# A change to a kernel

A Trainium2 kernel in Tile. Each change is traced through the code before it is run; then its result is given, and at the end why.

## The inputs

From the reference program:

~~~python
D_MODEL = 1024
BATCH = 1
SEQ = 2048
DEPTH = 1
D_MIX = 2 * D_MODEL
D_ATT = D_MIX // 2
ATT_HEAD_DIM = 64
ATT_HEADS = D_ATT // ATT_HEAD_DIM
ATT_STEPS = 128
DILATIONS = (1, 4, 16)
D_SSM = D_MIX - D_ATT
SSM_HEAD_DIM = 64
SSM_HEADS = D_SSM // SSM_HEAD_DIM
SSM_GROUPS = 2
SSM_STATE = 128
CONV_WIDTH = 4
CHUNK = 128
D_CONV = D_SSM + 2 * SSM_GROUPS * SSM_STATE
D_IN_PROJ = 4 * D_ATT + D_SSM + D_CONV + SSM_HEADS
SPLITS = (D_ATT, 2 * D_ATT, 3 * D_ATT, 4 * D_ATT, 4 * D_ATT + D_SSM, 4 * D_ATT + D_SSM + D_CONV)
NORM_EPS = 1e-5
kernel_name = 'hybrid_dilated_attn_ssd_block'
_drawn_inputs = setup_inputs
def setup_inputs(seed: int = 0) -> dict:
    key = jax.random.key(seed)
    ks = jax.random.split(key, 14)
    beta = (8.0 * DEPTH) ** -0.25
    f32 = jnp.float32
    x = jax.random.normal(ks[0], (BATCH, SEQ, D_MODEL), f32)
    col_scale = np.ones((D_IN_PROJ,), np.float32)
    col_scale[2 * D_ATT:3 * D_ATT] = beta
    col_scale[4 * D_ATT + D_SSM:4 * D_ATT + 2 * D_SSM] = beta
    w_in = jax.random.normal(ks[1], (DEPTH, D_MODEL, D_IN_PROJ), f32) * (D_MODEL ** -0.5) * jnp.asarray(col_scale)
    conv_w = jax.random.normal(ks[2], (DEPTH, CONV_WIDTH, D_CONV), f32) * (CONV_WIDTH ** -0.5)
    conv_b = 0.02 * jax.random.normal(ks[3], (DEPTH, D_CONV), f32)
    dt0 = jnp.exp(jax.random.uniform(ks[4], (DEPTH, SSM_HEADS), f32, math.log(1e-3), math.log(1e-1)))
    dt_bias = dt0 + jnp.log(-jnp.expm1(-dt0))
    a_log = jnp.log(jax.random.uniform(ks[5], (DEPTH, SSM_HEADS), f32, 1.0, 16.0))
    d_skip = 1.0 + 0.1 * jax.random.normal(ks[6], (DEPTH, SSM_HEADS), f32)
    att_norm_g = 1.0 + 0.1 * jax.random.normal(ks[7], (DEPTH, D_ATT), f32)
    ssm_norm_g = 1.0 + 0.1 * jax.random.normal(ks[8], (DEPTH, D_SSM), f32)
    w_out = jax.random.normal(ks[9], (DEPTH, D_MIX, D_MODEL), f32) * (D_MIX ** -0.5) * beta
    ln_g = 1.0 + 0.1 * jax.random.normal(ks[10], (DEPTH, D_MODEL), f32)
    ln_b = 0.02 * jax.random.normal(ks[11], (DEPTH, D_MODEL), f32)
    return {'x': x, 'w_in': w_in, 'conv_w': conv_w, 'conv_b': conv_b, 'dt_bias': dt_bias,
            'a_log': a_log, 'd_skip': d_skip, 'att_norm_g': att_norm_g, 'ssm_norm_g': ssm_norm_g,
            'w_out': w_out, 'ln_g': ln_g, 'ln_b': ln_b}
def setup_inputs(seed=0):
    import zlib
    import numpy as np
    out = dict(_drawn_inputs(seed))
    spreads = {}
    factors = {'conv_b': 3.806, 'ln_b': 2.849, 'd_skip': 2.683}
    for name, (base, spread) in spreads.items():
        noise = np.random.default_rng([zlib.crc32(name.encode()), seed]).standard_normal(out[name].shape)
        drawn = base * np.exp(spread * noise) if base else spread * noise
        out[name] = __import__('jax').numpy.asarray(drawn.astype(out[name].dtype))
    for name, factor in factors.items():
        out[name] = (out[name] * factor).astype(out[name].dtype)
    return out
~~~

## The kernel

This version passes the check below. Parts that the changes do not touch are left out, as marked.

~~~python
from contextlib import ExitStack
import numpy as np
import concourse.bass as bass
import concourse.tile as tile
from concourse import mybir
from concourse._compat import with_exitstack
F32 = mybir.dt.float32
F32R = mybir.dt.float32r
AF = mybir.ActivationFunctionType
OP = mybir.AluOpType
PSUM = bass.MemoryType.PSUM
DRAM = bass.MemoryType.DRAM
S = 2048
D = 1024
NR = 16
NJ = 128
BIG = 1.0e30
EPS = 1e-5
RR = [4 * (r % 4) + r // 4 for r in range(NR)]
# ... lines 20 to 22 left out
def hybrid_layer(ctx, tc, xb, xc, w52, wv, wdt, convw, convb, dtb, alog, dskp, gcol, wout,
                 lng, lnb, tabs, cst, out):
    nc = tc.nc
    def dap(t, off, ap):
        return bass.AP(tensor=t.tensor, offset=t.offset + off, ap=ap)
# ... lines 28 to 32 left out
    d_q = [dtile(f"d_q{i}", [128, S]) for i in range(8)]
    d_k = [dtile(f"d_k{i}", [128, S]) for i in range(8)]
    d_za = [dtile(f"d_za{i}", [128, S]) for i in range(8)]
# ... lines 36 to 46 left out
    d_ua = dtile("d_ua", [16, 128, 7, 128])
    d_st = [dtile(f"d_st{i}", [3, 4, S]) for i in range(8)]
    d_wd = [dtile(f"d_wd{i}", [3, 2, S]) for i in range(8)]
# ... lines 50 to 56 left out
    with ExitStack() as c1:
# ... lines 58 to 61 left out
        def home(nm, x, dt=F32R):
            return tp.tile([128, 4, 512], dt, name=f"T{nm}{x}")
        wp = c1.enter_context(tc.tile_pool(name="wp", bufs=1, reuse_waits="tile"))
# ... lines 65 to 70 left out
        def flush():
            while later.get(count[0]):
                later[count[0]].pop(0)()
            count[0] += 1
        class Tokens:
# ... lines 76 to 86 left out
            def load(self, nm, queue, ks=(0, 1, 2, 3), n=4):
                src = xb[self.p, self.BLOCK[nm]]
                few = nm == "R12" and not self.wide
# ... lines 90 to 93 left out
                elif ks[0] == 0:
                    self.r[nm] = home(*self.place[nm], F32)
                for k in ks[::n]:
                    t = self.r["X"][k] if few else self.r[nm][:, k:k + n].rearrange("p k t -> p (k t)")
                    queue.dma_start(t, src[:, 512 * k:512 * (k + n)])
            def at(self, nm, s):
                return self.r["X"][s.start] if nm == "X" else self.r[nm][:, s]
            def minus(self, o, a, b, ks, place=None):
                if place and ks[0] == 0:
                    self.r[o] = home(*place, F32)
                for s in self.cut(ks, (o, a, b)):
                    x, y, z = [self.at(n, s) if n == "X" else self.at(n, s) for n in (o, a, b)]
# ... lines 106 to 108 left out
            def split(self, nm, src, ks):
                if ks[0] == 0:
                    T[nm] = [home(nm, x) for x in "hl"]
                for s in self.cut(ks, (src,)):
                    h, l, r = T[nm][0][:, s], T[nm][1][:, s], self.at(src, s)
                    if src == "X":
                        h, l = h[:, 0], l[:, 0]
                    nc.scalar.copy(h, r)
# ... lines 117 to 126 left out
            def step(self, n, ks=(0, 1, 2, 3)):
                f, *a = self.steps[n]
                place = a.pop() if isinstance(a[-1], tuple) else None
# ... lines 130 to 133 left out
        def column_load(q, ct0, ct1, queue, part=False):
            def load(nm, ct, h):
                q[nm] = wp.tile([128, 4, 128], F32, name="wr", bufs=7)
                queue.dma_start(q[nm], w52[ct][:, 4 * h:4 * h + 4, :])
            def first():
                if not part:
# ... lines 140 to 142 left out
            return steps if part else steps + [lambda: load("A21", ct1, 0)]
        def wide_load(q, s, pool):
            def load(nm, queue, ks=(0, 1, 2, 3)):
                ci, kh = int(nm[1]) - 1, int(nm[2]) - 1
                if ks[0] == 0:
                    q[nm] = pool.tile([128, 4, 256], F32, name=nm) if nm != "A12" else wp.tile([128, 4, 256], F32, name="w4")
                a, b = ks[0], ks[-1] + 1
                queue.dma_start(q[nm][:, a:b].rearrange("p k c -> p (k c)"), wv[s, ci, kh][:, 256 * a:256 * b])
# ... lines 151 to 168 left out
        def column_side(W, q, save, low=nc.gpsimd):
            tt = lambda o, a, b, op=OP.subtract: nc.vector.tensor_tensor(q[o], q[a], q[b], op=op)
            def two(i, nm, ks=(0, 1, 2, 3)):
                s = slice(ks[0], ks[-1] + 1)
                h, l, r = W[i][:, 0, s], W[i][:, 1, s], q[nm][:, s]
                nc.scalar.copy(h, r)
# ... lines 175 to 177 left out
            def sums():
                tt("S1", "A21", "A22", OP.add)
# ... lines 180 to 186 left out
        def column_reload(W, u, q):
            def step(i):
# ... lines 189 to 191 left out
                else:
                    nm = {0: "A11", 2: "A12", 5: "A22"}[i]
                    nc.scalar.copy(t[:, 0], q[nm])
                    nc.gpsimd.tensor_tensor(t[:, 1], q[nm], t[:, 0].bitcast(F32), op=OP.subtract)
# ... lines 196 to 200 left out
        def keep(ps):
            e = ev.tile([128, 512], F32, name="ev")
            nc.scalar.copy(e, ps)
            return e
        def products(W, fin, to=None):
            def mm(ps, i, start=True):
# ... lines 207 to 214 left out
            def put(ci, q, a, e, op=OP.add):
                if to:
                    v = lambda x: x.rearrange("p (s j) -> p s j", j=NJ)
# ... lines 218 to 222 left out
            mm(pa, 0)
            p1 = keep(pa)
            flush()
            mm(pc, 1)
            p5 = keep(pc)
            flush()
            mm(pb, 2)
            put(0, 0, pb, p1)
            flush()
            mm(pa, 3, False)
            u2 = keep(pa)
            flush()
            mm(pc, 4, False)
            put(0, 1, pc, u2)
            flush()
            mm(pd, 5)
            p4 = keep(pd)
            flush()
            mm(pa, 6, False)
# ... lines 242 to 244 left out
        def wide_products(W, fin, ramp=False, more=lambda nm: None):
            def mm(ps, i, start=True):
# ... lines 247 to 250 left out
                for r, k in order:
                    o, t = ps[r // 2][:, 256 * (r % 2):256 * (r % 2) + 256], slice(r * NJ, r * NJ + NJ)
# ... lines 253 to 257 left out
            def put(ci, q, a, e, op=OP.add):
# ... lines 259 to 264 left out
            def first():
                p5.extend(both(mm(pc, 1)))
                more("T1")
                flush()
            def second():
                put(0, 0, mm([ss.tile([128, 512], F32, name="ss") for _ in range(2)], 2), p1)
# ... lines 271 to 273 left out
            p1 = both(mm(pa, 0))
# ... lines 275 to 278 left out
            mm(pa, 3, False)
# ... lines 280 to 282 left out
            mm(pc, 4, False)
# ... lines 284 to 286 left out
            mm(pd, 5)
            p4 = both(pd)
            flush()
            mm(pa, 6, False)
# ... lines 291 to 293 left out
        def fin_v(s, p):
            def f(ci, q, b, e):
                for x in range(2):
                    nc.sync.dma_start(dap(d_v[0], 4 * (8 * p + 4 * q + 2 * b + x) * D + 512 * s + 256 * ci,
                                          [[64 * D, 32], [D, 4], [1, 256]]), e[:, 256 * x:256 * x + 256])
            return f
        def steps_of(p, pool, wd):
            banks = {0: pp.tile([128, 512], F32, name="pp")}
            e = pool.tile([128, 512], F32, name="de")
            def sums(nm):
                c, a, x = {"B11": (0, 0, 0), "T1": (1, 0, None), "B21": (0, 1, 1), "B22": (1, 1, 2)}[nm]
# ... lines 305 to 307 left out
                for k in range(4):
                    for j, w in ((0, 32), (1, 16)):
                        nc.tensor.matmul(ps[0:w, :], wd[:, k + 4 * a, 0:w], T[nm][j][:, k],
                                         start=(a == k == j == 0), stop=(k == 3 and j == 1), skip_group_check=True)
                if x is not None:
                    nc.scalar.copy(e[32 * x:32 * x + 32], ps[0:32])
            def turn():
                ps = ss.tile([128, 512], F32, name="ss")
                for r in range(4):
                    nc.tensor.transpose(ps[:, 96 * r:96 * r + 96], e[0:96, r * NJ:r * NJ + NJ], ident[0:96, 0:96])
                y = pool.tile([128, 3, 4, 32], F32, name="dt4")
                nc.scalar.copy(y, ps[:, 0:384].rearrange("p (r x c) -> p x r c", x=3, r=4))
                add = lambda o, a, b: nc.vector.tensor_tensor(o, a, b, op=OP.add)
                z = y[:, :, :, 0:16]
                add(z, z, y[:, :, :, 16:32])
                add(z[:, 2], z[:, 2], z[:, 0])
                nc.sync.dma_start(d_dt[:, 8 * p:8 * p + 8].rearrange("p (x r) c -> p x r c", x=2), z[:, 1:3])
            return sums, turn
        def split_w(e, hf, raw, t):
            g = gc[:, e:e + 1]
            nc.scalar.activation(t[:, 0], raw, AF.Copy, scale=g)
            nc.vector.scalar_tensor_tensor(t[:, 1], raw, g, t[:, 0].bitcast(F32), op0=OP.mult, op1=OP.subtract)
# ... lines 330 to 335 left out
        def fin_z(p, i):
            def f(ci, q, e):
                nc.scalar.activation(e, e, AF.Silu)
                s = 512 * (2 * p + q)
                nc.sync.dma_start(d_za[i + ci][:, s:s + 512], e)
# ... lines 341 to 346 left out
        def fin_zs(p, i):
            t = cp.tile([128, 16, 2, 8, 8], F32, name="ez", bufs=1)
            def f(ci, q, e):
                nc.scalar.activation(t[:, :, ci, 4 * q:4 * q + 4].rearrange("p n r j -> p r n j"),
                                     e.rearrange("p (r n j) -> p r n j", r=4, j=8), AF.Silu)
                if (ci, q) == (1, 0):
                    nc.sync.dma_start(dap(d_zs[i // 4], 256 * p + i % 4 * 64,
# ... lines 354 to 360 left out
        def conv_tile(i, U):
            u = cp.tile([128, 19, NJ], F32, name="U", bufs=2)
            for tb in range(2):
                nc.gpsimd.dma_start(u[:, 3 + tb:19:4, :], d_cu[i][:, tb].rearrange("p (s j) -> p s j", j=NJ))
            nc.gpsimd.dma_start(u[:, 0, 1:NJ], d_cu[i][:, 1, 3 * NJ:4 * NJ - 1])
            nc.gpsimd.memset(u[:, 0:3, 0:1], 0.0)
            U.append(u)
        def conv_fin(i, U):
            def f(ci, q, e):
                nc.vector.tensor_copy(U[ci][:, 1 + q, 1:NJ], U[ci][:, 17 + q, 0:NJ - 1])
# ... lines 371 to 374 left out
        def conv_steps(U, i):
# ... lines 376 to 380 left out
            def tap(c, j):
                nc.vector.scalar_tensor_tensor(acc[c], U[:, 4 * c + j:4 * c + j + 4, :].rearrange("p s j -> p (s j)"),
                                               cw[:, i, j:j + 1], acc[c], op0=OP.mult, op1=OP.add)
            def last(c):
                if c == 0:
                    out.append(cp.tile([128, 16, NR, 8], F32, name="co", bufs=1))
# ... lines 387 to 393 left out
                if i < 8:
                    t = d_xs[i // 4]
                    nc.sync.dma_start(dap(t, (i % 4) * 128, [[512, 128], [128 * 512, 16], [1, 128]]), o2)
                else:
                    t = d_bc[i % 2]
                    nc.sync.dma_start(dap(t, ((i - 8) // 2) * 128, [[4096, 128], [256, 16], [1, 128]]), o2)
            steps = []
            for c in range(4):
# ... lines 402 to 405 left out
                steps.append((2 + (3 * c + 2) // 2, lambda c=c: last(c)))
            return steps
        def decays(dp):
# ... lines 409 to 415 left out
            bb = lambda a: a[:, None, :].to_broadcast([128, 16, 16])
            v3 = lambda a: a.rearrange("p (n h) -> p n h", h=16)
            xr = dp.tile([128, 16, 16], F32, name="xr")
            for r in range(NR):
                nc.sync.dma_start(xr[8 * r:8 * r + 8], dap(d_dt, r * 16, [[256, 8], [2048, 16], [1, 16]]))
            yield
            nc.vector.tensor_tensor(xr, xr, bb(dtbt), op=OP.add)
# ... lines 423 to 426 left out
            nc.vector.tensor_scalar(z, u, 2.0, None, op0=OP.add)
            nc.vector.reciprocal(z, z)
            nc.vector.tensor_tensor(z, z, u, op=OP.mult)
            yield
            z2 = dp.tile([128, 16, 16], F32, name="z2")
            nc.vector.tensor_tensor(z2, z, z, op=OP.mult)
            h = dp.tile([128, 16, 16], F32, name="h")
            nc.vector.tensor_scalar(h, z2, 2.0 / 17, 2.0 / 15, op0=OP.mult, op1=OP.add)
            for m in (13, 11, 9, 7, 5, 3, 1):
                nc.vector.tensor_tensor(h, h, z2, op=OP.mult)
                nc.vector.tensor_scalar(h, h, 2.0 / m, None, op0=OP.add)
                if m in (11, 7, 3):
                    yield
            nc.vector.tensor_tensor(h, h, z, op=OP.mult)
            nc.vector.tensor_scalar(xr, xr, 0.0, None, op0=OP.max)
            nc.vector.tensor_tensor(dts, xr, h, op=OP.add)
            yield
            nc.scalar.activation(al, al, AF.Exp)
            nc.vector.tensor_scalar(al, al, -1.0, None, op0=OP.mult)
            adt = dp.tile([128, 16, 16], F32, name="adt")
            nc.vector.tensor_tensor(adt, dts, bb(al), op=OP.mult)
# ... lines 448 to 464 left out
            nc.sync.dma_start(dap(d_cs, 0, [[128, 128], [128 * 128, 2], [1, 128]]), cst2)
        def copy_v(s, b):
            o = (b % 4 * 512 + b // 4 * 16) * D + 512 * s
            nc.gpsimd.dma_start(dap(d_v[1], b * 128 * D + 512 * s, [[16 * D, 8], [D, 16], [1, 512]]),
                                dap(d_v[0], o, [[64 * D, 8], [D, 16], [1, 512]]))
        b64 = lambda a, n, g: a[:, n, 8 * g:8 * g + 8][:, :, None].to_broadcast([128, 8, 64])
# ... lines 471 to 479 left out
        def ssd_decay(A):
            n, g = A["n"], A["g"]
            A["csb"] = csb = sd.tile([128, 8, 128], F32, name="csb", bufs=1)
            nc.scalar.dma_start(csb, dap(d_cs, (n * 16 + g * 8) * 128, [[0, 128], [128, 8], [1, 128]]))
        def ssd1(A):
# ... lines 485 to 489 left out
            nc.vector.tensor_tensor(h64(xdt), h64(px), b64(dts, n, g), op=OP.mult)
# ... lines 491 to 493 left out
            if n < 15:
                A["bs"] = bs = [sd.tile([128, 128], F32R, name=f"bs{p}", bufs=b) for p, b in (("h", 2), ("l", 1))]
                nc.scalar.copy(bs[0], pb[:, 0:128])
                A["xde"] = xde = sd.tile([128, 512], F32, name="xde")
                nc.gpsimd.tensor_tensor(h64(xde), h64(xdt), b64(een, n, g), op=OP.mult)
# ... lines 499 to 502 left out
        def ssd2(A):
            n, g, csb, mt, pb = [A[k] for k in ("n", "g", "csb", "mt", "pb")]
            nc.scalar.activation(mt, mt, AF.Exp, scale=-1.0)
            nc.vector.tensor_tensor(pb[:, 256:384], pb[:, 128:256], tri, op=OP.mult)
            if n < 15:
                nc.vector.tensor_tensor(A["bs"][1], pb[:, 0:128], A["bs"][0].bitcast(F32), op=OP.subtract)
            nc.vector.tensor_tensor(mt, mt, pb[:, 256:384][:, None, :].to_broadcast([128, 8, 128]), op=OP.mult)
            if n < 15:
                A["xds"] = xds = [sd.tile([128, 512], F32R, name=f"xde{p}") for p in "hl"]
                nc.scalar.copy(xds[0], A["xde"])
# ... lines 513 to 518 left out
        def ssd3(A):
            g = A["g"]
            A["xd"] = xd = sd.tile([128, 4, 128], F32, name="xd")
            A["zt"] = zt = sd.tile([128, 2, 4, 64], F32, name="zt", bufs=1)
            nc.scalar.dma_start(zt, d_zs[g][A["n"]])
        def ssd4(A):
            n, g, xdt, mt, xd = [A[k] for k in ("n", "g", "xdt", "mt", "xd")]
            if n:
# ... lines 527 to 531 left out
                nc.vector.tensor_tensor(y, v4(po), y, op=OP.mult)
                if n < 15:
                    nc.gpsimd.tensor_tensor(h64(H[g]), h64(H[g]), b64(dec, n, g), op=OP.mult)
# ... lines 535 to 539 left out
            for c in range(4):
                nc.vector.scalar_tensor_tensor(xd[:, c], A["xs"][:, c], dsk[:, 4 * g + c:4 * g + c + 1],
                                               pd[:, 128 * c:128 * c + 128], op0=OP.mult, op1=OP.add)
            if n:
                nc.gpsimd.tensor_tensor(xd, xd, y, op=OP.add)
        def ssd5(A):
            n, g, xd, zt = [A[k] for k in ("n", "g", "xd", "zt")]
            if n < 15:
# ... lines 548 to 551 left out
                if n:
                    nc.vector.tensor_tensor(H[g], H[g], pst, op=OP.add)
# ... lines 554 to 556 left out
            nc.vector.tensor_tensor(yz, yz, zt.rearrange("p h c l -> p c h l"), op=OP.mult)
# ... lines 558 to 572 left out
        def ssd_plan():
            nonlocal sd, H
            cps.close()
            sd = c1.enter_context(tc.tile_pool(name="sd", bufs=1, side="right", reuse_waits="tile"))
# ... lines 577 to 579 left out
            for i, at in enumerate(spots):
                n0 = at - count[0]
# ... lines 582 to 592 left out
        def ask(m, n, queue):
# ... lines 594 to 596 left out
            if kind == "v":
                if n == 1 and ph == 1 and i == 1:
                    f = wide_load(Q.setdefault(m + 1, {}), i, vr)
                    for t, nm in ((0, "A11"), (0, "A21"), (1, "A22"), (1, "A12")):
                        after(t, lambda nm=nm: f(nm, queue))
# ... lines 602 to 606 left out
            for t, f in zip(times, column_load(Q.setdefault(m + n, {}), ct, ct + 1, queue, ph == 2)):
# ... lines 608 to 628 left out
        E = mybir.EngineType
        cps, sub = ExitStack(), ExitStack()
        cp = cps.enter_context(tc.tile_pool(name="cpa", bufs=1, side="right", reuse_waits="tile"))
        with tc.manual_schedule(engines={E.PE, E.DVE, E.Activation, E.Pool}):
# ... lines 633 to 659 left out
            nc.scalar.copy(wdr[:, :, 0:16], wdraw)
# ... lines 661 to 688 left out
            for m, (ph, (kind, i)) in enumerate(jobs):
                p = ph % 2
                if m + 1 < len(jobs):
                    prepare(m)
                    if jobs[m + 1][0] != ph:
                        tok = Tokens(jobs[m + 1][0] % 2)
                        for t, nm in ((0, "R12"), (1, "R11"), (3, "R22"), (5, "R21")):
                            after(t, lambda nm=nm, k=tok: k.load(nm, nc.gpsimd))
# ... lines 697 to 701 left out
                if kind == "v":
# ... lines 703 to 710 left out
                    more = lambda nm, m=m, dt=dt: [dt[0](n) for n in MORE.get(m, {}).get(nm, ())]
# ... lines 712 to 748 left out
    with ExitStack() as c2:
        qk = [c2.enter_context(tc.tile_pool(name=f"qk{i}", bufs=1, side="right", reuse_waits="tile")) for i in range(2)]
        stp = c2.enter_context(tc.tile_pool(name="stp", bufs=2, side="right", reuse_waits="tile"))
        cm_ = c2.enter_context(tc.tile_pool(name="cm", bufs=1, side="right", reuse_waits="tile"))
        psN = c2.enter_context(tc.tile_pool(name="psN", bufs=1, space=PSUM, reuse_waits="tile"))
        io = c2.enter_context(tc.tile_pool(name="io", bufs=1, reuse_waits="tile"))
        psS = c2.enter_context(tc.tile_pool(name="psS", bufs=4, space=PSUM, reuse_waits="tile"))
        psT = c2.enter_context(tc.tile_pool(name="psT", bufs=2, space=PSUM, reuse_waits="tile"))
        f2 = lambda a: a.rearrange("p r j -> p (r j)")
        f4 = lambda a: a.rearrange("p a b j -> p (a b j)")
        def load_pair(pr):
            A = {"pr": pr, "num": [], "tab": {}, "v": {}, "vs": {}}
            A["st"] = stp.tile([128, 192], F32, name="st")
            return A
        def load_x(A, x):
            t = qk[A["pr"] % 2].tile([128, NR, NJ], F32, name=x)
            nc.gpsimd.dma_start(f2(t), (d_q if x == "q" else d_k)[A["pr"]])
            A[x] = {0: t} if x == "q" else t
        def load_tab(A, d, queue=nc.sync):
            pr = A["pr"]
            tb = A["tab"][d] = io.tile([128, 2, (128, 320, 320)[d]], F32, name=f"tb{d}", bufs=1)
            c0 = (0, 128, 448)[d]
            queue.dma_start(tb, tabs[2 * pr:2 * pr + 2, :, c0:c0 + tb.shape[2]].rearrange("h p c -> p h c"))
        def load_v(A, x, d):
            o, t, c0 = int(x == "vs"), io.tile([128, 16, 128], F32, name=x, bufs=3), A["pr"] * 128
            A[x][d] = t
            if d == 0:
                for j in range(4):
                    nc.gpsimd.dma_start(t[j:128:4], dap(d_v[0], j * D + c0, [[64 * D, 32], [4 * D, 16], [1, 128]]))
            else:
                nc.gpsimd.dma_start(t[:, 0:16 - o], dap(d_v[d % 2], 64 * o * D + c0,
# ... lines 780 to 789 left out
        def first(d, qd, b):
            return d == 0 or qd == 0 and (d == 1 or b == 0)
# ... lines 792 to 804 left out
        def cols(d, qd, half, i):
            w = 128 if first(d, qd, 2 * i + half) else 192
            return slice(384 - w, 384) if i else slice(0, w)
        def keys(A, d, qd, bq, h, a):
            k, f = A["k"][64 * h:64 * h + 64], first(d, qd, bq)
            if d == 0:
                return k[:, 4 * qd + bq, :]
            w = 16 if d == 1 else 4
            j = 2 * w * (qd if d == 1 else 4 * qd + bq)
# ... lines 814 to 816 left out
        def scores(A, d, qd, half):
            P = io.tile([128, 2, 512], F32, name="P", bufs=3)
            tab = A["tab"][d]
            sp = [psS.tile([128, 512], F32, name="S") for h in range(2)]
            for i in range(2):
                blk, cs = 4 * qd + 2 * i + half, cols(d, qd, half, i)
                for h in range(2):
                    for a in range(2):
                        o, kv = sp[h][64 * a:64 * a + 64, cs], keys(A, d, qd, 2 * i + half, h, a)
# ... lines 826 to 829 left out
            for h in range(2):
                for i in range(2):
                    blk, cs = 4 * qd + 2 * i + half, cols(d, qd, half, i)
                    t = tab[:, h, 0:128] if cs.stop - cs.start == 128 else tab[:, h, 128:320]
                    nc.vector.tensor_tensor_reduce(P[:, h, cs], sp[h][:, cs], t, -0.125, 3.0e38, OP.add, OP.min,
                                                   accum_out=stat(A, 0, d, h, blk))
            for h in range(2):
                for i in range(2):
                    blk, cs = 4 * qd + 2 * i + half, cols(d, qd, half, i)
# ... lines 839 to 847 left out
        def transposes(d, qd, half, P):
# ... lines 849 to 852 left out
            pt = io.tile([128, 2, 2, 128], F32, name="PT", bufs=4)
            nc.vector.tensor_copy(pt, tp)
            new = [i for i in range(2) if not first(d, qd, 2 * i + half)]
            if not new:
                return pt, None
            tc_ = psT.tile([128, 2, 2, 128], F32, name="T")
            for h in range(2):
                nc.tensor.transpose(tc_[:, 0, h], P[:, h, 128:256], ident)
            pc = io.tile([128, 2, 128], F32, name="PC", bufs=2)
            rows = slice(64 * new[0], 128)
            nc.vector.tensor_copy(pc[rows], tc_[rows, 0])
            return pt, pc
        def values(A, d, qd, half, pts):
            pt, pc = pts
            if half == 0:
                if qd == 0:
                    A["num"].append(cm_.tile([128, NR, NJ], F32, name="num", bufs=6))
                A["N"] = [psN.tile([128, 512], F32, name=f"N{i}") for i in range(2)]
            num, v, vs = A["num"][d], A["v"][d], A["vs"].get(d)
            at = lambda bq: 4 * bq + qd if d == 1 else 4 * qd + bq
            out = lambda i, h, lo, hi: A["N"][i][64 * h:64 * h + 64, 128 * half + lo:128 * half + hi]
            def mm(o, l, r, start):
                nc.tensor.matmul(o, l, r, start=start, stop=True, skip_group_check=True)
            for i in range(2):
                m = at(2 * i + half)
                if first(d, qd, 2 * i + half):
                    for h in range(2):
                        mm(out(i, h, 0, 128), v[:, m, 64 * h:64 * h + 64], pt[:, h, i], half == 0)
                    continue
                for a in range(2):
                    for h in range(2):
                        w = (v, vs)[a != i][:, m - (a == i == 0 or a != i), 64 * h:64 * h + 64]
                        mm(out(i, h, 64 * a, 64 * a + 64), w, pt[:, h, i, 64 * a:64 * a + 64], half == 0 and a == 0)
            for a in range(2):
                for i in range(2):
                    m, rows = at(2 * i + half), slice(64 * i, 64 * i + 64)
                    if first(d, qd, 2 * i + half):
                        continue
                    for h in range(2):
                        w = v[rows, m - i] if a == i else vs[rows, m - 2 * i]
                        mm(out(i, h, 64 * a, 64 * a + 64), w[:, 64 * h:64 * h + 64],
                           pc[rows, h, 64 * a:64 * a + 64], False)
            if half == 1:
# ... lines 896 to 902 stand in the diff
                    else:
                        j = 8 * (4 * qd + 2 * i)
                        nc.scalar.copy(num[:, :, j:j + 16].rearrange("p r (n j) -> p n r j", j=4),
                                       nm.rearrange("p (n r j) -> p n r j", r=16, j=4))
        def statistics(A, part):
            pr, st, dst = A["pr"], A["st"], d_st[A["pr"]]
            w = (128, 64)[part]
            ps = psT.tile([128, 512], F32, name="T")
            nc.tensor.transpose(ps[0:w, 0:128], st[:, 128 * part:128 * part + w], ident)
            t = cm_.tile([128, 128], F32, name="sT", bufs=1)
            rows, j = ((slice(64, 128), 16), (slice(0, 64), 4))[part]
            if part == 0:
                nc.scalar.copy(t[0:64], ps[0:64, 0:128])
            nc.scalar.copy(t[rows].rearrange("p (r a j) -> p a r j", a=2, j=j),
                           ps[rows, 0:128].rearrange("p (a r j) -> p a r j", a=2, j=j))
            if part == 0:
                nc.sync.dma_start(dap(dst, 0, [[128, 64], [1, 128]]), t[0:64])
                for n in range(4):
                    nc.sync.dma_start(dap(dst, 4 * S + 32 * n, [[512, 16], [128, 4], [1, 32]]),
                                      t[64 + 16 * n:80 + 16 * n].rearrange("b (s j) -> b s j", j=32))
            else:
                for kh in range(4):
                    nc.sync.dma_start(dap(dst, (8 + kh) * S, [[8, 16], [128, 16], [1, 8]]),
                                      t[16 * kh:16 * kh + 16].rearrange("b (r j) -> b r j", j=8))
        def gather(A):
            cm = A["cm"] = cm_.tile([128, 3, 2, 32], F32, name="cm")
            (nc.sync if A["pr"] == 7 else nc.gpsimd).dma_start(cm, dap(d_st[A["pr"]], 0, [[32, 128], [2 * S, 6], [1, 32]]))
        def weights(A, part):
            m_, s_ = A["cm"][:, :, 0], A["cm"][:, :, 1]
            if part == 0:
                mm = A["mm"] = cm_.tile([128, 32], F32, name="mm")
# ... lines 934 to 948 stand in the diff
            eng = nc.vector if last else nc.gpsimd
            pv = lambda a: a.rearrange("p r (n j) -> p r n j", j=8)
# ... lines 951 to 960 stand in the diff
            elif k < 5:
                eng.tensor_tensor(A["wb"], A["wb"], A["acc"], op=OP.add)
                A["acc"] = A["wb"]
            elif last:
                for i in range(4):
                    u7.append(io.tile([128, 2, 2, 128], F32, name="PT", bufs=4).rearrange("p a b t -> p (a b) t"))
# ... lines 967 to 978 stand in the diff
        def big(name, dt=F32R):
            pool, n = ring[name]
            return f2(pool.tile([128, NR, NJ], dt, name=name.split("_")[0], bufs=n))
        def load_w(e, hf, name=None):
            if name:
                W[e] = big(name).rearrange("p (a c) -> p a c", a=2)
            s = slice(0, D) if hf is None else slice(hf * 512, hf * 512 + 512)
            nc.gpsimd.dma_start(W[e][:, :, s], d_wo[e][:, :, s])
        def row():
            return f2(io.tile([128, 2, 512], F32, name="P", bufs=3))
        def part(t, a):
            return t[:, a * D:a * D + D].rearrange("p (c t) -> p c t", t=128)
        def fetch_raw(n, br, u=None):
            u = raw[n, br] = (row() if u is None else u).rearrange("p (c t) -> p c t", t=128)
            queue = nc.gpsimd if (n, br) in ((0, 0), (1, 0)) else nc.sync
            if br:
                for g in range(2):
                    queue.dma_start(u[:, 4 * g:4 * g + 4], d_us[g][n])
            else:
                queue.dma_start(u[:, 0:7], d_ua[n])
        def split(n, br, cs=slice(0, 8), parts=(0, 1)):
            if (n, br) not in SP:
                SP[n, br] = free.pop(0)
            u, t = raw[n, br], SP[n, br]
            if not br and cs.stop == 8:
                nc.vector.tensor_copy(u[:, 7, :], u7[n // 4][:, n % 4])
            if 0 in parts:
                nc.scalar.copy(part(t, 0)[:, cs], u[:, cs])
            if 1 in parts:
                (nc.gpsimd if (n, br) == (0, 1) else nc.vector).tensor_tensor(
                    part(t, 1)[:, cs], u[:, cs], part(t, 0)[:, cs].bitcast(F32), op=OP.subtract)
        def squares(n, br):
            u = raw.pop((n, br))
            nc.scalar.activation(u, u, AF.Square)
            tbs.append(tbs.pop(0))
            sr[n, br] = f2(io.tile([128, 2, 128], F32, name=tbs[0], bufs=1))[:, 0:128]
            nc.vector.tensor_reduce(sr[n, br], u.rearrange("p c t -> p t c"), axis=mybir.AxisListType.X, op=OP.add)
        def residual(n):
            o = O[n] = os_[n // 2][:, n % 2 * D:n % 2 * D + D] if n < 4 else O.pop(n - 4)
            (nc.gpsimd if n < 2 else nc.scalar if n < 4 else nc.sync).dma_start(o, xc[n * 128:(n + 1) * 128, :])
        def scaled(n):
            nc.scalar.activation(O[n], O[n], AF.Copy, scale=ALPHA)
        raw, sr, tbs = {}, {}, ["tb1", "tb2"]
        banks = [("S", psS), ("S", psS), ("S", psS), ("S", psS), ("T", psT), ("T", psT)]
        pns = ["N0", "N1"]
        def product(n, br, hf):
            t = SP[n, br]
            uh, ul = part(t, 0), part(t, 1)
            s = slice(hf * 512, hf * 512 + 512)
            name, pool = banks[0]
            banks.append(banks.pop(0))
            ps = pool.tile([128, 512], F32, name=name)
            for e in range(8):
                wh, wl = W[8 * br + e][:, 0, s], W[8 * br + e][:, 1, s]
                nc.tensor.matmul(ps, uh[:, e, :], wh, start=(e == 0), stop=False)
                nc.tensor.matmul(ps, uh[:, e, :], wl, start=False, stop=False)
                nc.tensor.matmul(ps, ul[:, e, :], wh, start=False, stop=(e == 7))
            if hf:
                free.append(SP.pop((n, br)))
                return ps
            pns.append(pns.pop(0))
            pn = psN.tile([128, 512], F32, name=pns[0])
            nc.tensor.matmul(pn[:, 0:1], sr.pop((n, br)), one, start=True, stop=True)
            r = small[:, 8 * n + br:8 * n + br + 1]
            nc.scalar.activation(r, pn[:, 0:1], AF.Sqrt, bias=epst, scale=1.0 / D)
            nc.vector.reciprocal(r, r)
            return ps
        def add(n, br, hf, ps):
            r, o = small[:, 8 * n + br:8 * n + br + 1], O[n][:, hf * 512:hf * 512 + 512]
            nc.vector.scalar_tensor_tensor(o, ps, r, o, op0=OP.mult, op1=OP.add)
        def norm(n):
            o = O[n]
            stt = small[:, 128 + 12 * (n % 2):140 + 12 * (n % 2)].rearrange("p (h c) -> p h c", h=2)
            for hf in range(2):
                nc.vector.bn_stats(stt[:, hf], o[:, hf * 512:hf * 512 + 512])
            mv = small[:, 8 * n + 2:8 * n + 4]
            nc.vector.bn_aggr(mv, stt)
            sd_ = small[:, 8 * n + 4:8 * n + 5]
            nc.scalar.activation(sd_, mv[:, 1:2], AF.Sqrt, bias=epst)
            nc.vector.reciprocal(sd_, sd_)
            rows = out[n * 128:(n + 1) * 128]
            if n == 15:
                for s in (slice(0, 512), slice(512, D)):
                    nc.vector.scalar_tensor_tensor(o[:, s], o[:, s], mv[:, 0:1], lg[:, s], op0=OP.subtract,
                                                   op1=OP.mult)
                    nc.vector.scalar_tensor_tensor(o[:, s], o[:, s], sd_, lb[:, s], op0=OP.mult, op1=OP.add)
                    nc.sync.dma_start(rows[:, s], o[:, s])
                return
            nc.vector.tensor_scalar(o, o, mv[:, 0:1], sd_, op0=OP.subtract, op1=OP.mult)
            nc.gpsimd.tensor_tensor(o, o, lg, op=OP.mult)
            nc.gpsimd.tensor_tensor(o, o, lb, op=OP.add)
            nc.sync.dma_start(rows, o)
        O = {}
        pairs = {}
        STEPS = {(0, 0, 0): (None, "v", 0, 2), (0, 0, 1): (None, "vs", 0, 2), (1, 0, 0): (0, "q", 1),
                 (1, 1, 0): (1, "k", 1), (1, 2, 0): (2, "v", 1, 0), (1, 3, 0): (3, None, 0), (2, 0, 0): (None, "v", 1, 1),
# ... lines 1075 to 1087 stand in the diff
                    if i == 0:
                        pairs[0] = load_pair(0)
                        load_tab(pairs[0], 0, nc.gpsimd)
                        load_x(pairs[0], "q")
                        load_x(pairs[0], "k")
                        for k in range(3):
                            if k:
                                load_tab(pairs[0], k, nc.gpsimd)
                            load_v(pairs[0], "v", k)
                            if k:
                                load_v(pairs[0], "vs", k)
                        permute(pairs[0], 1)
                    if (d, qd, half) == (0, 0, 0):
                        permute(pairs[pr], 2)
                    pts[i] = scores(pairs[pr], d, qd, half)
                    if i < 4:
                        warm(pairs[0])
                if 0 <= i - TA < len(todo):
                    pr, d, qd, half = todo[i - TA]
                    pts[i - TA] = transposes(d, qd, half, pts[i - TA])
                if i > TA:
                    pr, d, qd, half = todo[i - TA - 1]
                    values(pairs[pr], d, qd, half, pts.pop(i - TA - 1))
                    if (d, qd, half) == (1, 3, 1):
                        statistics(pairs[pr], 0)
                    if (d, qd, half) == (2, 3, 1):
# ... lines 1114 to 1127 stand in the diff
                        split(0, 1, parts=(1,))
                    if at in STEPS:
                        k, x, nx, *dd = STEPS[at]
                        if pr == 7 and k is None and d == 0:
                            x = None
                        if pr and k is not None:
                            combine(pairs[pr - 1], k)
                        if x and pr + nx < 8 and (pr or nx):
                            if dd:
                                load_v(pairs[pr + nx], x, dd[0])
                            else:
                                load_x(pairs[pr + nx], x)
                    if pr == 7 and at in ((1, 0, 0), (1, 0, 1)):
                        load_v(pairs[7], ("v", "vs")[half], 2)
                    if at == (2, 2, 0) and pr < 7:
                        permute(pairs[pr + 1], 1)
                    if pr < 7:
                        continue
                    for e, hf, name in LOADS.get(at, ()):
                        load_w(e, hf, name)
                    if at == (2, 3, 0):
                        os_.append(big("k_1", F32))
                        for n in range(2):
                            residual(n)
                    if at == (2, 0, 0):
                        zt7 = cm_.tile([128, NR, NJ], F32, name="num", bufs=6)
                        nc.gpsimd.dma_start(f2(zt7), d_za[7])
                        X = big("ex", F32)
# ... lines 1156 to 1161 stand in the diff
            free.append(big("ex"))
            fetch_raw(2, 1)
# ... lines 1164 to 1171 stand in the diff
                     ((0, 0), (1, 0), (2, 0), (0, 1), (1, 1), (2, 1), (3, 0), (3, 1))]
            items += [(k, hf) for k in range(8, 32) for hf in range(2)]
            splits = {0: 2, 3: 3, 5: 5, 7: 6, 11: 7, 12: 8, 13: 9}
            splits.update({2 * k - 5: k for k in range(10, 32)})
            adds = []
            for i, (k, hf) in enumerate(items):
                n, br = ops[k]
                ps = product(n, br, hf)
                adds.append((n, br, hf, ps))
                if i == 2:
                    for j in range(2):
                        scaled(j)
                    add(*adds.pop(0))
                    add(*adds.pop(0))
                    for j in range(3):
                        combine(A, j)
                    load_w(0, 0, "num")
                    fetch_raw(3, 1)
                    residual(2)
                    residual(3)
                if i > 4:
                    while adds:
                        add(*adds.pop(0))
                if br == 0 and hf:
                    norm(n)
# ... lines 1197 to 1202 stand in the diff
                    if j >= 7 and j + 1 < 32 and ops[j + 1][1]:
                        residual(ops[j + 1][0])
                        scaled(ops[j + 1][0])
                if i == 3:
                    fetch_raw(0, 0)
                    for j in range(2, 4):
                        scaled(j)
                    for j in range(3, 6):
                        combine(A, j)
                        if j < 5:
                            add(*adds.pop(0))
                if i == 4:
                    for e, name in enumerate(("num", "vs", "v", "wb", "num", "wb", "num")):
                        load_w(1 + e, 0, name)
                        if e == 2:
                            fetch_raw(1, 0)
                    for e in range(8):
                        load_w(e, 1)
                    lgb = big("wb", F32)
                    lg, lb = lgb[:, 0:D], lgb[:, D:2 * D]
                    nc.sync.dma_start(lg, dap(lng, 0, [[0, 128], [1, D]]))
                    nc.sync.dma_start(lb, dap(lnb, 0, [[0, 128], [1, D]]))
                    split(0, 0)
                    while adds:
                        add(*adds.pop(0))
                    squares(0, 0)
                    fetch_raw(2, 0)
def _tables():
    slopes = (2.0 ** (-8.0 * np.arange(1, 17) / 16)).astype(np.float32)
    p = np.arange(128)
    t = np.zeros((16, 128, 768), np.float32)
    def fill(lo, qpos, kpos, dil):
        steps = qpos - kpos
        ok = (steps >= 0) & (steps <= 128)
        for h in range(16):
            t[h, :, lo:lo + steps.shape[1]] = np.where(ok, np.float32(-8.0) * slopes[h] * (steps * dil).astype(np.float32),
                                                       np.float32(-8.0 * BIG))
    fill(0, p[:, None], p[None, :], 16)
    c = np.arange(192)
    for lo, dil, within, kw in ((128, 4, 4 * (p % 16) + p % 64 // 16, 16 * (p % 64 // 16) + 4 * (p % 4) + p % 16 // 4),
                                (448, 1, 16 * (p % 4) + np.array(RR)[p % 64 // 4],
                                 16 * (p % 4) + np.array(RR)[p % 64 // 4])):
# ... lines 1245 to 1256 left out
def _arrays(x, w_in, conv_w, conv_b, dt_bias, a_log, d_skip, att_norm_g, ssm_norm_g, w_out, ln_g, ln_b):
    A = {}
# ... lines 1259 to 1261 left out
    A["xc"] = x0.reshape(16, 8, 16, 1024)[:, :, RR].transpose(0, 2, 1, 3).reshape(S, 1024)
# ... lines 1263 to 1278 left out
def kernel(**inputs):
# ... lines 1280 to 1285 left out
    args.append(nc.dram_tensor("out_0_dram", (S, D), F32, kind="ExternalOutput").ap())
# ... lines 1287 to 1290 left out
    return np.ascontiguousarray(got.reshape(16, 16, 8, 1024)[:, RR].transpose(0, 2, 1, 3).reshape(1, S, 1024))
~~~

## The check

Each version is built for the chip and then run in the instruction-level simulator with its race detector on. The run must end, and the outputs must be finite and agree with the reference within bounds. A version can fail by a data race, a semaphore race, a deadlock, NaN or inf, wrong values, a read of memory that it has not written, or a refusal by the build. The simulator fills memory that was never written with NaN and refuses most reads of bytes that still belong to an earlier tile. Tile gives a tile its slot at its first write; tiles of one tag take their slots in the order in which the code first writes them, while other ready work may be reordered; a deadlock over slots is found when the kernel is built. The race detector takes semaphore waits and drains, with what follows from them, as order. Queue order serves between TensorE's matmuls and transposes, except in the row-tile case below; on another engine it does not order a compute instruction's write after an earlier compute instruction's read, whatever the distance. It also counts as data races, when nothing orders them, two engines on one PSUM bank and 32-partition quadrant, reads included; two matmuls from different row tiles of one tiling mode into one bank and quadrant; and two Pool instructions in which different Q7 cores both read or both write the same 16 partitions, the cores being counted from each operand's start partition. A wait on an engine's compute instruction covers its earlier compute instructions. Most reads of SBUF or PSUM bytes last written under another tensor's name are refused, padding included.

## Change 1, to the kernel above

~~~diff
--- before.py
+++ after.py
@@ -896,7 +896,8 @@
                 for i in range(2):
                     nm = A["N"][i][:, 0:256]
                     if d == 0:
-                        nc.scalar.copy(f2(num[:, 4 * qd + 2 * i:4 * qd + 2 * i + 2, :]), nm)
+                        copy = nc.vector.tensor_copy if i else nc.scalar.copy
+                        copy(f2(num[:, 4 * qd + 2 * i:4 * qd + 2 * i + 2, :]), nm)
                     elif d == 1:
                         o = num.rearrange("p (b s) (n a j) -> p n b a s j", b=4, a=2, j=16)[:, qd, 2 * i:2 * i + 2]
                         nc.scalar.copy(o, nm.rearrange("p (b a s j) -> p b a s j", b=2, a=2, s=4))
@@ -934,15 +935,28 @@
                 nc.vector.tensor_tensor(mm, m_[:, 0], m_[:, 1], op=OP.min)
                 nc.vector.tensor_tensor(mm, mm, m_[:, 2], op=OP.min)
                 nc.vector.tensor_tensor(m_, mm[:, None, :].to_broadcast([128, 3, 32]), m_, op=OP.subtract)
+            mm = A["mm"]
+            if part == 1:
                 nc.scalar.activation(m_, m_, AF.Exp)
-                return
-            mm = A["mm"]
-            nc.vector.tensor_tensor(s_, s_, m_, op=OP.mult)
-            nc.vector.tensor_tensor(mm, s_[:, 0], s_[:, 1], op=OP.add)
-            nc.vector.tensor_tensor(mm, mm, s_[:, 2], op=OP.add)
-            nc.vector.reciprocal(mm, mm)
-            nc.vector.tensor_tensor(m_, m_, mm[:, None, :].to_broadcast([128, 3, 32]), op=OP.mult)
-            nc.sync.dma_start(dap(d_wd[A["pr"]], 0, [[32, 128], [2 * S, 3], [1, 32]]), m_)
+                nc.vector.tensor_tensor(s_, s_, m_, op=OP.mult)
+                nc.vector.tensor_tensor(mm, s_[:, 0], s_[:, 1], op=OP.add)
+                nc.vector.tensor_tensor(mm, mm, s_[:, 2], op=OP.add)
+            if part == 2:
+                nc.vector.reciprocal(mm, mm)
+                nc.vector.tensor_tensor(m_, m_, mm[:, None, :].to_broadcast([128, 3, 32]), op=OP.mult)
+                nc.sync.dma_start(dap(d_wd[A["pr"]], 0, [[32, 128], [2 * S, 3], [1, 32]]), m_)
+        def broadcast(A, d):
+            wb = A["w", d] = cm_.tile([128, NR, NJ], F32, name="wb", bufs=3)
+            if d and A["pr"] < 7:
+                nc.vector.memset(wb[:, 0, 0:1], 0.0)
+            for h in range(2):
+                nc.sync.dma_start(f2(wb[64 * h:64 * h + 64]), dap(d_wd[A["pr"]], (d * 2 + h) * S, [[0, 64], [1, S]]))
+        def load_z(A):
+            A["zt"] = cm_.tile([128, NR, NJ], F32, name="wb", bufs=3)
+            nc.sync.dma_start(f2(A["zt"]), d_za[A["pr"]])
+        def keep_u(A, queue):
+            queue.dma_start(dap(d_ua, A["pr"] * 128, [[7 * 128, 128], [128 * 7 * 128, 16], [1, 128]]),
+                            A["u"].rearrange("p (n t) -> p n t", t=128))
         def combine(A, k):
             pr = A["pr"]
             last = pr == 7
@@ -951,10 +965,9 @@
             pu = lambda a: a.rearrange("p (n r j) -> p r n j", r=NR, j=8)
             if k in (0, 1, 3):
                 d = k - k // 2
-                wb = A["wb"] = cm_.tile([128, NR, NJ], F32, name="wb", bufs=3)
-                for h in range(2):
-                    nc.sync.dma_start(f2(wb[64 * h:64 * h + 64]),
-                                      dap(d_wd[pr], (d * 2 + h) * S, [[0, 64], [1, S]]))
+                if last:
+                    broadcast(A, d)
+                wb = A["wb"] = A.pop(("w", d))
                 eng.tensor_tensor(wb, A["num"][d], wb, op=OP.mult)
                 if k == 0:
                     A["acc"] = wb
@@ -967,12 +980,12 @@
                     eng.tensor_tensor(u7[i].rearrange("p n (r j) -> p r n j", j=8), pv(A["acc"])[:, :, 4 * i:4 * i + 4],
                                       pv(zt7)[:, :, 4 * i:4 * i + 4], op=OP.mult)
             else:
-                zt = cm_.tile([128, NR, NJ], F32, name="wb", bufs=3)
-                nc.sync.dma_start(f2(zt), d_za[pr])
+                zt = A["zt"]
                 u = f2(cm_.tile([128, NR, NJ], F32, name="wb", bufs=3))
                 eng.tensor_tensor(pu(u), pv(A["acc"]), pv(zt), op=OP.mult)
-                (nc.gpsimd if pr == 6 else nc.sync).dma_start(dap(d_ua, pr * 128, [[7 * 128, 128], [128 * 7 * 128, 16], [1, 128]]),
-                                  u.rearrange("p (n t) -> p n t", t=128))
+                A["u"] = u
+                if pr == 6:
+                    keep_u(A, nc.gpsimd)
         ring = {"ex": (io, 3), "v": (io, 3), "vs": (io, 3), "num": (cm_, 6), "wb": (cm_, 3)}
         ring.update({f"{x}_{i}": (qk[i], 1) for x in "qk" for i in range(2)})
         W, SP, u7, free, os_ = {}, {}, [], [], []
@@ -1075,13 +1088,13 @@
                  (2, 1, 0): (4, "vs", 1, 1), (2, 2, 0): (5, None, 0)}
         LOADS = {(0, 0, 0): ((8, None, "k_0"),), (1, 0, 1): ((9, None, "q_0"),), (1, 1, 0): ((10, None, "ex"),),
                  (1, 2, 0): ((11, None, "vs"),), (1, 2, 1): ((12, 0, "q_1"),), (1, 3, 0): ((13, 0, "v"),),
-                 (2, 0, 0): ((14, 0, "v"), (15, 0, "vs")), (2, 1, 0): ((12, 1, None), (13, 1, None)),
-                 (2, 1, 1): ((14, 1, None), (15, 1, None))}
+                 (2, 0, 0): ((14, 0, "v"), (15, 0, "vs")), (2, 2, 0): ((12, 1, None), (13, 1, None)),
+                 (2, 2, 1): ((14, 1, None), (15, 1, None))}
         todo = [(pr, d, qd, half) for pr in range(8) for d in range(3) for qd in range(4) for half in range(2)]
         pts = {}
         TA = 2
         E = mybir.EngineType
-        with tc.manual_schedule(engines={E.PE, E.DVE, E.Activation, E.Pool}):
+        with tc.manual_schedule(engines={E.PE, E.DVE, E.Activation, E.Pool, E.SP}):
             for i in range(len(todo) + TA + 1):
                 if i < len(todo):
                     pr, d, qd, half = todo[i]
@@ -1114,14 +1127,22 @@
                         statistics(pairs[pr], 1)
                         gather(pairs[pr])
                     at = d, qd, half
-                    if pr and at in ((0, 2, 1), (0, 3, 0)):
-                        weights(pairs[pr - 1], qd - 2)
+                    if pr and at in ((0, 2, 1), (0, 3, 0), (0, 3, 1)):
+                        weights(pairs[pr - 1], 2 * qd + half - 5)
                     if at == (0, 0, 0) and pr < 7:
                         pairs[pr + 1] = load_pair(pr + 1)
+                    if at == (0, 0, 0) and pr:
+                        if pr > 1:
+                            keep_u(pairs[pr - 2], nc.sync)
+                        load_tab(pairs[pr], 1)
                     if pr and at == (0, 3, 0):
                         load_tab(pairs[pr], 2)
-                    if pr < 7 and at in ((1, 0, 0), (2, 1, 0)):
-                        load_tab(pairs[pr + 1], d - 1)
+                    if pr and at in ((0, 3, 1), (1, 1, 0), (1, 2, 1)):
+                        broadcast(pairs[pr - 1], d + (at == (1, 2, 1)))
+                    if pr < 7 and at == (1, 1, 1):
+                        load_tab(pairs[pr + 1], 0)
+                    if pr and at == (2, 0, 0):
+                        load_z(pairs[pr - 1])
                     if pr == 7 and at in ((2, 0, 1), (2, 1, 0)):
                         split(0, 1, slice(4 * qd, 4 * qd + 4), (0,))
                     if pr == 7 and at == (2, 1, 0):
@@ -1156,6 +1177,7 @@
                         for j in range(2):
                             fetch_raw(j, 1, X[:, j * D:j * D + D])
                         free += [big("num"), big("num")]
+        with tc.manual_schedule(engines={E.PE, E.DVE, E.Activation, E.Pool}):
             A = pairs[7]
             small = stp.tile([128, 192], F32, name="st")
             os_.append(X)
@@ -1164,8 +1186,6 @@
             squares(0, 1)
             split(1, 1)
             squares(1, 1)
-            weights(A, 0)
-            weights(A, 1)
             ops = [(n, 1) for n in range(4)] + [(n, 0) for n in range(4)]
             ops += [(n, br) for n in range(4, 16) for br in (1, 0)]
             items = [(4 * j + k, hf) for j in range(2) for k, hf in
@@ -1197,6 +1217,9 @@
                 if i in splits:
                     j = splits[i]
                     split(*ops[j])
+                    if i == 0:
+                        for n in range(3):
+                            weights(A, n)
                     squares(*ops[j])
                     for m in (j + 2,) if 4 < j < 30 else ():
                         fetch_raw(*ops[m])
~~~

### Trace

1. Hunks in order.
- `values`: for d == 0, the i = 1 copy of bank tile N1 into `num` moves to VectorE.
- `weights`: two parts become three. New helpers `broadcast`, `load_z` and `keep_u` use tag "wb" (3 slots), `d_wd`, `d_za` and `d_ua`.
- `combine`: pops `("w", d)`, uses `A["zt"]`, and stores `A["u"]`.
- `LOADS`: keys move from (2,1,x) to (2,2,x).
- The loop's manual schedule gains SP.
- Loop calls: three weights points, new table points, broadcasts, `load_z`, `keep_u`.
- The tail gets its own schedule block, and pair 7's weights move into item i == 0.

2. Does the VectorE copy collide in PSUM or use an illegal operand? `A["N"]` holds two [128, 512] F32 tiles, N0 and N1, each 2 KiB per partition, so one whole bank each. ScalarE reads N0 and VectorE reads N1, which are different banks. VectorE may read PSUM, and the write is fp32 in SBUF. The ranges of `num` are blocks 4qd..4qd+1 for ScalarE and 4qd+2..4qd+3 for VectorE, so they are disjoint. `f2` gives 256 columns, matching `nm`. Pool's later read in `combine` has two producers, and both are ordinary tracked writes. The next N1 tile must wait on VectorE rather than ScalarE, again through the tile's release. No fault.

3. Does the split of `weights` keep its arithmetic? The index is 2·qd + half − 5: (0,2,1) gives 0, (0,3,0) gives 1, (0,3,1) gives 2. Part 0 allocates `mm` and forms min minus m. Part 1 takes Exp, multiplies s and sums into `mm`. Part 2 takes the reciprocal, scales `m_` and stores to `d_wd`. `mm = A["mm"]` stands before both conditions, so part 0 falls through harmlessly. The old sequence is reproduced. The next gather into `cm` comes at (2,3,1), after part 2 has been issued.

4. Does each `combine` find its key? For pr ≥ 1, `broadcast` at (0,3,1) has d = 0; at (1,1,0) d = 1; at (1,2,1) 1 + True = 2. Pops: k = 0 at (1,0,0) takes d = 0, k = 1 at (1,1,0) takes 1, k = 3 at (1,3,0) takes 3 − 1 = 2. At (1,1,0) the broadcast block stands above `if at in STEPS`, so the key is there. At (0,3,1) the weights block, with its store to `d_wd`, stands above the broadcast, so the DRAM read follows its write. `load_z` at (2,0,0) precedes k = 5 at (2,2,0). For pair 7, `if last: broadcast(A, d)` fills the key just before the pop. Names close.

5. Can three "wb" slots block with SP now in program order? For one pair:
- w0 is taken at (0,3,1) and w1 at (1,1,0).
- k = 2 at (1,2,0) adds w0 into w1, the last use of w0.
- w2 is taken at (1,2,1); live are w1 and w2.
- zt is taken at (2,0,0); live are w1, w2, zt.
- k = 4 at (2,1,0) adds w1 into w2; w1 ends.
- u is taken at (2,2,0); live are w2, zt, u. The multiply then ends w2 and zt.

u stays live until `keep_u` at the next pair's (0,0,0), where pr − 2 names that pair: pair 0 is combined during pr = 1 and stored at pr = 2. The next w0 comes at (0,3,1), later. Pairs 0 to 5 are stored this way, the last at pr = 7. Pair 6 is stored at once by `if pr == 6: keep_u(A, nc.gpsimd)`. So at every fourth allocation, the needed last access is already earlier in code order. With all five engines following code order, no wait points forward.

6. What of the one-element memset? For d = 1 and 2 it writes `wb[:, 0, 0:1]` on all 128 partitions. Both half-tile DMAs overlap it, on partitions 0–63 and 64–127, so each follows the VectorE write, which carries the wait on the slot's former readers. The DMAs then overwrite all 2048 columns, the zero included; nothing reads it. VectorE may wait on Pool's k = 2 at (1,2,0), and that work needs only the earlier w0 and w1. No circle. For d = 0 there is no memset; the SP DMA takes the slot itself, and the second half follows on the same queue after that wait.

7. Tables with one slot each: scores run three iterations ahead of `values`.
- tab 0 of the next pair loads at index 11; this pair's last d = 0 scores were index 7, and the next pair's first use is iteration 24, issued when values is at 21.
- tab 1 of pair pr loads at its index 0, while scores stand at 3; first use is index 8. The former pair's last use was its own index 15.
- tab 2 loads at index 6, with scores at 9; first use is 16.

Pair 0 has all three from i == 0, and `pairs[pr + 1]` exists from (0,0,0). Each load is after the old tile's last reader and before the new reader.

8. Could SP's strict order jam on another DMA? `statistics` waits on ScalarE copies made just before. `keep_u` waits on Pool's u, issued in the previous pair. The X fetches wait on an "ex" slot, in the same code place as before. The DMA page of the Trainium skill says issue on one queue does not order completion; for `d_wd` store and reload and the `d_ua` store, order comes from tracked dependencies on the DRAM tiles, not the queue. Some lines, `permute` among them, are left out and cannot be judged.

9. `LOADS`: halves hf = 1 of W[12] to W[15] load into tiles already created at (1,2,1), (1,3,0) and (2,0,0). Their first reader is `product(0, 1, 1)` in the tail. Later placement changes no tag order.

10. Tail: `gather(pairs[7])` runs at (2,3,1). Weights 0 to 2 are issued at item 0, since `splits` holds 0; the first `combine(A, 0)` is at i == 2. So `d_wd[7]` is stored in code before its broadcast. Tail "wb" order is w0, w1 (i = 2), w2 (i = 3), then W tiles and `lgb` at i == 4. w0 dies at k = 2; w1 dies at k = 4; w2 dies at k = 5, with `u7` written to "PT". Pair 6's u is released by its Pool store. All uses stand before i == 4. SP is outside the second block, but data and slot waits remain.

11. Weighing: no key, slot, bank or table order was found broken. The riskiest new access is u kept live across the pair boundary in a three-slot tag; it closes with `keep_u(pairs[pr - 2], nc.sync)` at (0,0,0), ahead of the broadcasts. Residual doubt lies in the unseen lines and the in-order SP queue. The forecast is a pass.

Verdict before the run: it passes the check (chance of passing: 85 in 100).

### Result

The version passed the check. It also gave the right result on a Trainium2 chip.

## Why change 1 passed

A near version produced NaN or inf:

~~~text
NonfiniteError: d_ua_111 has 16384 nan elements, 14.285714285714285%
~~~

From that version to this one:

~~~diff
--- before.py
+++ after.py
@@ -952,4 +952,7 @@
             for h in range(2):
                 nc.sync.dma_start(f2(wb[64 * h:64 * h + 64]), dap(d_wd[A["pr"]], (d * 2 + h) * S, [[0, 64], [1, S]]))
+        def load_z(A):
+            A["zt"] = cm_.tile([128, NR, NJ], F32, name="wb", bufs=3)
+            nc.sync.dma_start(f2(A["zt"]), d_za[A["pr"]])
         def keep_u(A, queue):
             queue.dma_start(dap(d_ua, A["pr"] * 128, [[7 * 128, 128], [128 * 7 * 128, 16], [1, 128]]),
@@ -978,6 +981,5 @@
                                       pv(zt7)[:, :, 4 * i:4 * i + 4], op=OP.mult)
             else:
-                zt = cm_.tile([128, NR, NJ], F32, name="wb", bufs=3)
-                nc.sync.dma_start(f2(zt), d_za[pr])
+                zt = A["zt"]
                 u = f2(cm_.tile([128, NR, NJ], F32, name="wb", bufs=3))
                 eng.tensor_tensor(pu(u), pv(A["acc"]), pv(zt), op=OP.mult)
@@ -1130,12 +1132,16 @@
                     if at == (0, 0, 0) and pr < 7:
                         pairs[pr + 1] = load_pair(pr + 1)
+                    if at == (0, 0, 0) and pr:
                         if pr > 1:
                             keep_u(pairs[pr - 2], nc.sync)
+                        load_tab(pairs[pr], 1)
                     if pr and at == (0, 3, 0):
                         load_tab(pairs[pr], 2)
                     if pr and at in ((0, 3, 1), (1, 1, 0), (1, 2, 1)):
                         broadcast(pairs[pr - 1], d + (at == (1, 2, 1)))
-                    if pr < 7 and at in ((1, 1, 1), (2, 1, 0)):
-                        load_tab(pairs[pr + 1], d - 1)
+                    if pr < 7 and at == (1, 1, 1):
+                        load_tab(pairs[pr + 1], 0)
+                    if pr and at == (2, 0, 0):
+                        load_z(pairs[pr - 1])
                     if pr == 7 and at in ((2, 0, 1), (2, 1, 0)):
                         split(0, 1, slice(4 * qd, 4 * qd + 4), (0,))
~~~

The place most easily broken is the delayed store of `u`. `combine` now leaves it in `A["u"]`, and pairs 0 to 5 reach `d_ua` only through `keep_u(pairs[pr - 2], nc.sync)`. That call stands under `if at == (0, 0, 0) and pr:` with `if pr > 1:`, so pr = 2 to 7 stores pairs 0 to 5. Pair 6 goes out at once by `if pr == 6: keep_u(A, nc.gpsimd)`, and pair 7 goes to `u7`. All seven slices of `d_ua` are therefore written before `queue.dma_start(u[:, 0:7], d_ua[n])` reads them.

In the near version `if pr > 1:` stood under `if at == (0, 0, 0) and pr < 7:`. pr = 2 to 6 stored pairs 0 to 4, and nothing stored pair 5. One `d_ua[n]` has 128·7·128 = 114688 elements, and one pair's slice of it is 128·128 = 16384, or 1/7 = 14.2857%. That is the message's count and percentage. The check's stated fill of unwritten memory with NaN turns the missed store into the nan elements. The rule comes from the code and the check's text: every slice that is read needs a store on some trip.

The trace in hindsight. Step 5 decided it: it ran the delayed store to its last trip, "Pairs 0 to 5 are stored this way, the last at pr = 7", which is exactly the trip the near version lost, and it placed pair 6 separately. Step 6's "may wait on Pool's k = 2" rests on a guess about which free "wb" slot is given. Step 8 left `permute` unjudged as left out. The pass settles for the simulator the doubt of step 11 about the in-order SP queue and unseen lines; the chip result was also right.

To carry over. When a store is deferred to a later loop trip, list which items the guard covers on the first and last trips, and match that list against every slice the later read takes.
